# A change to a kernel

A Trainium2 kernel in raw Bass. Each change is traced through the code before it is run; then its result is given, and at the end why.

## The inputs

From the reference program:

~~~python
D_MODEL = 1024
BATCH = 1
SEQ = 512
DEPTH = 4
DEC_BATCH = 8
DEC_SEQ = 4
PAST_LEN = 256
PAGE_SIZE = 128
N_MIXERS = 3
N_HG_LAYERS = (DEPTH + 2) // 3
N_AT_LAYERS = (DEPTH + 1) // 3
N_RW_LAYERS = DEPTH // 3
HG_HEADS = 8
HG_DK = 128
HG_DV = D_MODEL // HG_HEADS
HG_FDIM = HG_HEADS * HG_DK
HG_CHUNK = 64
HG_F_MIN = 1e-30
AT_HEADS = 8
AT_HD = D_MODEL // AT_HEADS // 2
AT_QBLK = 128
SUBLN_EPS = 1e-5
RW_HEAD = 64
RW_HEADS = D_MODEL // RW_HEAD
RW_DECAY_LORA = 64
RW_AAA_LORA = 64
RW_GATE_LORA = 128
RW_GN_EPS = 64e-5
D_FF = 256 * ((8 * D_MODEL + 3 * 256 - 1) // (3 * 256))
RMS_EPS = 1e-6
kernel_name = 'hybrid_hgrn2_diffattn_rwkv7_decode_step'
~~~

The reference program's inputs, by name, type and shape:

~~~text
x_prompt: float32 [1, 512, 1024]
x_sample: float32 [8, 4, 1024]
cache_k: float32 [1, 20, 128, 8, 128]
cache_v: float32 [1, 20, 128, 8, 128]
page_table: int32 [8, 2]
state_hgrn: float32 [2, 8, 8, 128, 128]
state_rwkv: float32 [1, 8, 16, 64, 64]
state_shift: float32 [1, 8, 1024]
norm_mix: float32 [4, 1024]
norm_ffn: float32 [4, 1024]
final_norm: float32 [1024]
ffn_w_in: float32 [4, 1024, 5632]
ffn_w_out: float32 [4, 2816, 1024]
hg_w_in: float32 [2, 1024, 4096]
hg_lb_raw: float32 [4, 1024]
hg_norm: float32 [2, 1024]
hg_w_out: float32 [2, 1024, 1024]
at_w_in: float32 [1, 1024, 3072]
at_lam: float32 [1, 4, 64]
at_subln: float32 [1, 128]
at_w_out: float32 [1, 1024, 1024]
rw_mix: float32 [1, 6, 1024]
rw_w_rkv: float32 [1, 3, 1024, 1024]
rw_w0: float32 [1, 1024]
rw_w1: float32 [1, 1024, 64]
rw_w2: float32 [1, 64, 1024]
rw_a0: float32 [1, 1024]
rw_a1: float32 [1, 1024, 64]
rw_a2: float32 [1, 64, 1024]
rw_g1: float32 [1, 1024, 128]
rw_g2: float32 [1, 128, 1024]
rw_k_k: float32 [1, 1024]
rw_k_a: float32 [1, 1024]
rw_r_k: float32 [1, 16, 64]
rw_ln_w: float32 [1, 1024]
rw_ln_b: float32 [1, 1024]
rw_w_o: float32 [1, 1024, 1024]
~~~

## The kernel

This version passes the check below. Parts that the changes do not touch are left out, as marked.

~~~python
import math
from contextlib import ExitStack
import numpy as np
import concourse.bass as bass
from concourse import mybir
F32 = mybir.dt.float32
I32 = mybir.dt.int32
F32R = mybir.dt.float32r
ALU = mybir.AluOpType
ACT = mybir.ActivationFunctionType
AX = mybir.AxisListType
D = 1024
P = 128
KC = D // P
NP_TOK = 512
NB, TB = 8, 4
NS_TOK = NB * TB
NT = NP_TOK + NS_TOK
# ... lines 19 to 26 left out
HEADS = 8
CH = 128
NCH = NP_TOK // CH
LEVELS = 8
# ... lines 31 to 44 left out
V_MIX, V_FFN, V_FIN, V_HG, V_RWMIX = 0, 4, 8, 9, 11
# ... lines 46 to 61 left out
def constants():
# ... lines 63 to 112 left out
    up, low, inc = same & (sb_ < sa), same & (sb_ > sa), same & (sb_ <= sa)
# ... lines 114 to 145 left out
    for layer in range(depth):
# ... lines 147 to 153 left out
def build(nc, T, depth=DEPTH):
    UB = unit_bases(depth)
    with ExitStack() as ctx:
        def sb(name, shape, dt=F32):
            return ctx.enter_context(nc.sbuf_tensor(name, shape, dt))
        S = Semaphores(nc, ctx)
# ... lines 160 to 163 left out
        O = sb("o", [P, KC * NT])
# ... lines 165 to 178 left out
        arena_t = sb("arena", [P, ARENA])
        PS = ctx.enter_context(nc.psum_tensor("ps", [P, 8, 512], F32))
        x3 = X[:, :].rearrange("p (c t) -> p c t", c=KC)
        h3 = H[:, :].rearrange("p (c t) -> p c t", c=KC)
        o3 = O[:, :].rearrange("p (c t) -> p c t", c=KC)
        vec3 = vec[:, :].rearrange("p (v c) -> p v c", v=NV)
        def const(name, rows=P):
            o, w = CO[name]
            return consts[0:rows, o:o + w]
# ... lines 188 to 198 left out
        hh, hl = (ar.take(KC * NT) for _ in range(2))
# ... lines 200 to 212 left out
        nm_acc = ar.take(NT)
        nm_sq = [ar.take(NT) for _ in range(2)]
# ... lines 215 to 217 left out
        hg_v, hg_gs = ar.take(NT + NS_TOK), ar.take(NT)
        hg_f, hg_q, hg_qp, hg_ks = (ar.take(w) for w in (NT, NT, NT, NT + NS_TOK))
# ... lines 220 to 223 left out
        hg_vt, hg_vts = ar.take(NP_TOK), ar.take(P)
# ... lines 225 to 318 left out
        for layer in range(depth):
# ... lines 320 to 323 left out
        def nth(name):
            return norms.index(name)
# ... lines 326 to 340 left out
        def _(sp):
# ... lines 342 to 369 left out
            def attention_units(layer):
# ... lines 371 to 389 left out
                sp.wait_ge(S("norm_rms"), nth(norm_name(layer, "m")) + 1)
# ... lines 391 to 399 left out
                with sp.Fori(2, HEADS - 1) as h:
# ... lines 401 to 413 left out
            def rwkv_units(layer):
                src, base = T[f"w_mix{layer}"], UB[layer, "mix"]
# ... lines 416 to 430 left out
            for layer in range(depth):
# ... lines 432 to 434 left out
                elif layer == LAYER_RW:
                    rwkv_units(layer)
                else:
                    units(T[f"w_mix{layer}"], D, UB[layer, "mix"], 0, 4 * HEADS, layer == 0)
# ... lines 439 to 450 left out
        def _(pe):
# ... lines 452 to 461 left out
            def norm(name, a):
                pe.wait_ge(S("norm_acc"), sums(name) + KC - 1)
                for hf in range(2):
                    mm = pe.matmul(PS[:, 2 * a + hf, 0:HALF], const("ones"), nm_acc[:, hf * HALF:(hf + 1) * HALF],
                                   start=True, stop=True)
                mm.then_inc(S("norm_ssq"), 1)
            def norm_part(squares, a, first):
                for hf in range(2):
                    mm = pe.matmul(PS[:, 2 * a + hf, 0:HALF], const("ones"), squares[:, hf * HALF:(hf + 1) * HALF],
                                   start=first, stop=not first, skip_group_check=True)
                return mm
            def folded(name):
                for last in range(2):
                    if last:
                        pe.wait_ge(S("norm_sq"), KC * nth(name) + KC)
                    else:
                        pe.wait_ge(S("norm_acc"), sums(name) + KC - 2)
                    src = nm_sq[(KC - 1) % 2] if last else nm_acc
                    for q in range(4):
                        mm = pe.matmul(PS[q * 32:(q + 1) * 32, 0, 0:NT // 4], const("ones")[:, 0:32],
# ... lines 482 to 484 left out
                for q in range(4):
                    rows = slice(q * 32, (q + 1) * 32)
                    mm = pe.matmul(PS[:, 4 + q, 0:NT // 4], const("ones")[rows, :], rstd[rows, 0:NT // 4], start=True, stop=True)
# ... lines 488 to 496 left out
            def feed_forward(layer):
# ... lines 498 to 506 left out
                for s in range(2):
                    unit0, block0 = 2 * HU * layer + HU * s, FC * layer + FU * s
                    def up(i, par, begin=False):
# ... lines 510 to 514 left out
                        for g in range(2):
                            pe.wait_ge(S("ff_wl"), i * 4 + (unit0 + 2 * par + g + 1))
                            if begin and not s and par and g:
                                pe.wait_ge(S("norm_rms"), nth(name) + 1)
# ... lines 519 to 524 left out
                    with pe.Fori(1, FU // 2) as i:
# ... lines 526 to 529 left out
                    with pe.Fori(0, KC // 2) as i:
# ... lines 531 to 534 left out
            def hgrn(layer):
                L = "hg_"
                j = layer // 3
                before = ("dr_v", "dr_g", "dr_f", "dr_q")
                def project(h, first, last, head0=False):
                    for n in range(first, last):
                        k, c = n // KC, n % KC
                        if c == 0:
                            pe.wait_ge(S(L + before[k]), h + 1)
                            pe.wait_ge(S(L + "wl"), h * 4 + (KC * j + k + 1))
                        if head0 and k == 0:
                            pe.wait_ge(S(L + "hl"), 2 * KC * j + c + 1)
                        mm = block_product(k % 2, k % 2, c, hh, hl, c == 0, c == KC - 1)
                        if c == KC - 1:
                            mm.then_inc(S("unit_done"), 1)
                def level_products(n, bank, c, keys, queries):
                    if n < SMALL:
                        for ts in hg_blocks:
                            mm = pe.matmul(PS[ts, bank, c * TILE:(c + 1) * TILE], keys[:, ts], queries[:, ts], start=True, stop=True)
                        return mm
                    w = 1 << (n - 1)
                    for t in range(0, P, 2 * w):
# ... lines 557 to 575 stand in the diff
                            ahead(3 if n in (1, 4) else 2)
                        pe.wait_ge(S(L + "lvl"), h * (LEVELS + 1) + n + 1)
                        q = hg_q if n == 0 else hg_qp
                        for c in range(NCH):
                            mm = level_products(n, 4 + n % 2, c, hg_ks[:, c * P:(c + 1) * P], q[:, c * P:(c + 1) * P])
                        if n <= 2:
# ... lines 582 to 599 stand in the diff
                        mm = pe.matmul(PS[:, 5, c * P:(c + 1) * P], hg_kt[:, c * P:(c + 1) * P],
                                       hg_vt[:, c * P:(c + 1) * P], start=True, stop=True)
                    mm.then_inc(S(L + "kv_mm"), 1)
                    pe.wait_ge(S(L + "vx"), h + 1)
                    for g in range(2):
                        rows = slice(g * NS_TOK, (g + 1) * NS_TOK)
# ... lines 606 to 611 stand in the diff
                        rows = slice(b % 4 * NS_TOK, (b % 4 + 1) * NS_TOK)
                        pe.matmul(PS[rows, 5, P:2 * P], hg_qx[:, b * NS_TOK:(b + 1) * NS_TOK], hg_s0[:, b * P:(b + 1) * P],
                                  start=b < 4, stop=b > 4, skip_group_check=True)
                    pe.matmul(PS[0:NS_TOK, 5, P:2 * P], hg_ats[0:NS_TOK, :], hg_vts[0:NS_TOK, :], start=False, stop=True,
                              skip_group_check=True).then_inc(S(L + "smp_mm"), 1)
                    for c in range(NCH):
                        cs = slice(c * P, (c + 1) * P)
# ... lines 619 to 631 stand in the diff
                    if c == KC - 1:
                        mm.then_inc(S("unit_done"), 1)
                project(j * HEADS, 0, KC, head0=True)
                if layer == 0:
                    pe.wait_ge(S("consts_in"), 16 * NCONST_LOADS)
# ... lines 637 to 644 stand in the diff
                pe.wait_ge(S(L + "out"), HEADS * (j + 1) + 1)
                norm_part(nm_acc, 2, True)
                out_block(0, KC - 1)
                pe.wait_ge(S("norm_sq"), KC * nth(name_o) + KC)
                norm_part(nm_sq[0], 2, False).then_inc(S("norm_ssq"), 1)
                out_block(1, KC - 1)
                for m in range(2, KC):
                    if m == 2:
                        pe.wait_ge(S("norm_rms"), nth(name_o) + 1)
                    if m == 3:
                        pe.wait_ge(S(L + "state"), HEADS * (j + 1) + 1)
                    for c in range(KC):
                        out_block(m, c)
# ... lines 658 to 667 left out
            def attention(layer):
                ident = const("ident")
                def keys(h, first, last, x_in=False):
                    for c in range(first, last):
# ... lines 672 to 677 left out
                        mm = block_product(1, 0, c, hh, hl, c == 0, c == KC - 1)
                    if last == KC:
                        mm.then_inc(S("unit_done"), 1)
                def queries(h, first, last, head0=False):
                    for c in range(first, last):
# ... lines 683 to 686 left out
                        mm = block_product(0, 1, c, hh, hl, c == 0, c == KC - 1)
                    if last == KC:
                        mm.then_inc(S("unit_done"), 1)
                def values(h, first, last, more):
                    for c in range(first, last):
# ... lines 692 to 694 left out
                        mm = block_product(0, 2, c, hh, hl, c == 0, c == KC - 1)
                    if last == KC:
                        mm.then_inc(S("unit_done"), 2 if more else 1)
                def out_block(m, c):
                    if c == 0:
                        if m < 4:
                            pe.wait_ge(S(("at_vt_ev", "at_ev_k", "at_scored", "at_o_ev")[m]),
                                       (HEADS, HEADS, 5 * HEADS + 1, HEADS + 1)[m])
                        else:
                            pe.wait_ge(S("at_x"), m + 1)
                        pe.wait_ge(S("at_wl"), 3 * HEADS + m + 1)
                    if m < 2:
                        pe.wait_ge(S("at_hl"), KC + c + 1)
                    mm = block_product(m % 4, m % 2, c, hh, hl, c == 0, c == KC - 1)
                    if c == KC - 1:
                        mm.then_inc(S("unit_done"), 1)
                def mix(h, more):
                    done = [0]
                    def ahead(n, out):
                        for _ in range(n if more else out):
                            b = done[0]
                            if more:
                                (keys, queries)[b // KC](h + 1, b % KC, b % KC + 1)
                            else:
                                out_block(1 - b // (KC - 1), b % (KC - 1))
                            done[0] += 1
                    def scores(n):
                        qb = NCH - 1 - n
# ... lines 723 to 731 left out
                    def turn(n):
                        if n == 0:
                            pe.wait_ge(S("at_o_ev"), h + 1)
                        else:
                            pe.wait_ge(S("at_pt_ev"), h * NCH + n)
                        pe.wait_ge(S("at_mixed"), h * NCH + n + 1)
                        for kb in range(NCH - n):
                            ks = slice(kb * P, (kb + 1) * P)
                            mm = pe.transpose(PS[:, 6, ks], at_p[n % 2][0][:, ks], ident)
                        mm.then_inc(S("at_pt_mm"), 1)
                    def weigh(n):
                        qb = NCH - 1 - n
                        pe.wait_ge(S("at_pt_ev"), h * NCH + n + 1)
# ... lines 745 to 758 left out
                    ahead(1, 0)
                    turn(0)
                    scores(3)
                    ahead(2, 0)
                    pe.wait_ge(S("at_ev_v"), h + 1)
                    for c in range(NCH):
                        pe.transpose(PS[:, 0, c * P:(c + 1) * P], at_v[:, c * P:(c + 1) * P], ident)
                    pe.transpose(PS[0:NS_TOK, 1, 0:P], at_v[:, NP_TOK:NT], ident).then_inc(S("at_vt_mm"), 1)
                    turn(1)
                    ahead(2, 0)
# ... lines 769 to 780 left out
                    ahead(1, 2)
                    weigh(1)
                    ahead(1, 2)
                    turn(3)
                    weigh(2)
                    ahead(1, 2)
                    weigh(3)
                    ahead(2, 2)
                    pe.wait_ge(S("at_pt_ev"), (h + 1) * NCH)
# ... lines 790 to 800 left out
                    ahead(2, 2)
# ... lines 802 to 813 left out
                    ahead(4, 4)
# ... lines 815 to 832 left out
            def rwkv(layer):
                base = UB[layer, "mix"]
                ident, blocks = const("ident"), const("blocks")
# ... lines 836 to 941 left out
                def turn(h, k):
# ... lines 943 to 950 left out
                    bank = 3 - k % 2
# ... lines 952 to 1035 left out
                def pair(h):
# ... lines 1037 to 1111 left out
                    for c in range(1, N2):
# ... lines 1113 to 1116 left out
                        bank, at = 4 + c % 2, c // 2 * C2
# ... lines 1118 to 1142 left out
                def out_block(m, c):
                    if c == 0:
                        if m < 4:
                            pe.wait_ge(S(("rw_g_ev", "rw_o_ev", "rw_gn_ev", "rw_state")[m]),
                                       (HEADS, HEADS, upto(GN_EV, "rt", HEADS - 1), HEADS)[m])
                        else:
                            pe.wait_ge(S("rw_x"), m + 1)
                        pe.wait_ge(S("rw_wl"), 3 * HEADS + m + 1)
                    if m < 2:
                        pe.wait_ge(S("rw_hl"), 3 * KC + c + 1)
                    mm = block_product((0, 3, 1, 2)[m % 4], m % 3, c, hh, hl, c == 0, c == KC - 1)
                    if c == KC - 1:
                        mm.then_inc(S("unit_done"), 1)
# ... lines 1156 to 1178 left out
                for m in range(2):
                    for c in range(KC - 1):
                        out_block(m, c)
                out_block(0, KC - 1)
                out_block(1, KC - 1)
                for m in range(2, KC):
                    for c in range(KC):
                        out_block(m, c)
# ... lines 1187 to 1191 left out
        def _(act):
            def square(name, src, c):
                if c > 2:
                    act.wait_ge(S("norm_acc"), sums(name) + c - 2)
                act.activation(nm_sq[c % 2] if c else nm_acc, src[:, c, :], ACT.Square).then_inc(S("norm_sq"), 1)
            def root(name, a):
                act.wait_ge(S("norm_ssq"), nth(name) + 1)
                act.activation(halves(rstd[:, :]), acc(a), ACT.Sqrt, scale=1.0 / D, bias=scratch[:, 0:1])\
                   .then_inc(S("norm_rms"), 1)
            def folded_root(name):
                act.wait_ge(S("norm_ssq"), nth(name) + 1)
                act.activation(rstd[:, 0:NT // 4], PS[:, 0, 0:NT // 4], ACT.Sqrt, scale=1024.0 / D, bias=scratch[:, 1:2])\
                   .then_inc(S("norm_rms"), 1)
            def high(L, gain, src, dst, c):
                act.activation(dst[:, c * NT:(c + 1) * NT], src[:, c, :], ACT.Copy, scale=vec3[:, gain, c:c + 1])\
                   .then_inc(S(L + "hh"), 1)
            def done(ubase, i, k):
                act.wait_ge(S("unit_done"), i * 4 + (ubase + k + 1))
            def hg_split(layer, h, n):
                base = UB[layer, "mix"] - 4 * HEADS * (layer // 3)
# ... lines 1212 to 1214 left out
            def at_split(layer, h, n):
                u = UB[layer, "mix"] + n
                act.wait_ge(S(f"slot_in{u % 4}"), h * 16 + 16 * (u // 4 + 1))
                act.activation(wh3[n][:, 0:D], ring[:, u % 4 * SLOT:u % 4 * SLOT + D], ACT.Copy).then_inc(S("at_wh"), 1)
            def rw_split(layer, n):
                u = UB[layer, "mix"] + n
# ... lines 1221 to 1228 left out
            def after_mixer(layer, c):
                x_sem, x0 = x_ready(layer, "m")
                act.wait_ge(S(x_sem), x0 + c + 1)
                high("ff_", V_FFN + layer, x3, ff_hh, c)
            def after_feed_forward(layer, c):
                x_sem, x0 = x_ready(layer, "f")
                act.wait_ge(S(x_sem), x0 + c + 1)
                if layer + 1 < depth and (layer + 1) % 3 == 0:
                    high("hg_", V_MIX + layer + 1, x3, hh, c)
                    if c >= KC - 2:
                        hg_split(layer + 1, (layer + 1) // 3 * HEADS, c - (KC - 2))
                if layer + 1 == LAYER_AT:
                    high("at_", V_MIX + layer + 1, x3, hh, c)
# ... lines 1242 to 1246 left out
            def feed_forward(layer):
                base = UB[layer, "ff"]
                for s in range(2):
# ... lines 1250 to 1268 left out
                    with act.Fori(1, FU // 2) as i:
# ... lines 1270 to 1279 left out
            def hgrn(layer):
                L = "hg_"
                j = layer // 3
                base = UB[layer, "mix"] - 4 * HEADS * j
                name_o = norm_name(layer, "o")
                def raw(h, k, first=False):
                    done(base, h, k)
                    hg_split(layer, h, k + 2)
                    if first and k == 0:
                        root(norm_name(layer, "m"), 2)
                    if k == 0:
                        act.wait_ge(S(L + "dr_f"), h + 1)
                        act.activation(hg_sgn, hg_sgp, ACT.Sigmoid, scale=-1.0)
                        act.activation(hg_sgp, hg_sgp, ACT.Sigmoid).then_inc(S(L + "ev_f"), 1)
                    if k == 1:
                        act.wait_ge(S(L + "dr_q"), h + 1)
                        act.activation(hg_qs, hg_qr, ACT.Sigmoid).then_inc(S(L + "ev_q"), 1)
# ... lines 1297 to 1312 stand in the diff
                                       hg_atc[ts, :].rearrange("p (c t) -> p c t", c=NCH), ACT.Copy)
# ... lines 1314 to 1334 stand in the diff
                    if m < KC - 2:
                        hg_split(layer, (j + 1) * HEADS, m + 2)
                    else:
                        ff_split(layer, 0, m - (KC - 2), D)
                    if m == 0:
                        root(name_o, 2)
                    after_mixer(layer, m)
                    square(norm_name(layer, "f"), x3, m)
            def attention(layer):
                base = UB[layer, "mix"]
# ... lines 1345 to 1353 left out
                def out_high(c):
                    act.activation(hh[:, c * NT:(c + 1) * NT], o3[:, c, :], ACT.Copy).then_inc(S("at_hh"), 1)
                def mix(h, more):
                    def probs(n):
                        keys = (NCH - n) * P
                        act.wait_ge(S("at_maxed"), h * NCH + n + 1)
# ... lines 1360 to 1363 left out
                    def turned(n):
                        keys = (NCH - n) * P
                        act.wait_ge(S("at_pt_mm"), h * NCH + n + 1)
                        if n > 1:
                            act.wait_ge(S("at_pv_mm"), h * NCH + n - 1)
                        act.activation(at_at[n % 2][:, 0:keys], PS[:, 6, 0:keys], ACT.Copy).then_inc(S("at_pt_ev"), 1)
                    def square_sum(n, bank, at):
                        act.activation(at_sq, PS[:, bank, at * P:(at + 1) * P], ACT.Square, accum_out=c_ssq[:, n:n + 1])
# ... lines 1372 to 1406 left out
                    act.wait_ge(S("at_pv_mm"), (h + 1) * NCH)
                    for qb in range(NCH):
# ... lines 1409 to 1413 left out
                    for half in range(2):
                        square_sum(NCH + half, 6, half)
# ... lines 1416 to 1424 left out
                with act.Fori(0, HEADS - 1) as h:
                    mix(h, True)
                mix(HEADS - 1, False)
# ... lines 1428 to 1435 left out
            def rwkv(layer):
                base = UB[layer, "mix"]
                folded_root(norm_name(layer, "m"))
                rw_split(layer, 1)
                def high_part(src, c):
                    act.activation(hh[:, c * NT:(c + 1) * NT], of_pair(src, c), ACT.Copy).then_inc(S("rw_hh"), 1)
# ... lines 1442 to 1472 left out
                def turned(h, k):
                    s = h % 2
                    act.wait_ge(S("rw_tm_mm"), upto(TM, TM[k], h))
                    bank = 3 - k % 2
                    if k < 4:
                        last = act.activation((rw_vtm, rw_ztm, rw_kptm, rw_bptm)[k], PS[:, bank, :], ACT.Copy)
                    else:
                        for rows, hd in zip(rw_rows, rw_heads):
                            act.activation(rw_tms[s][rows, 0:2 * HD], PS[rows, bank, 0:2 * HD], ACT.Copy)
                            last = act.activation(rw_tms[s][hd, 2 * HD:3 * HD], PS[hd, bank, 2 * HD:3 * HD], ACT.Copy)
# ... lines 1483 to 1518 left out
                def pair(h):
                    s, n, g = h % 2, h + 1, h - 1
                    more, former = n < HEADS, g >= 0
                    def state(c):
# ... lines 1523 to 1632 left out
                for m in range(KC):
# ... lines 1634 to 1636 left out
                    elif m >= KC - 2:
# ... lines 1638 to 1640 left out
            for c in range(KC):
# ... lines 1642 to 1645 left out
                high("hg_", V_MIX, x3, hh, c)
# ... lines 1647 to 1654 left out
        def _(dve):
            def factor(name):
                dve.wait_ge(S("norm_rms"), nth(name) + 1)
                dve.reciprocal(rstd[:, :], rstd[:, :])
                dve.drain()
            def folded_factor(name):
                dve.wait_ge(S("norm_rms"), nth(name) + 1)
# ... lines 1662 to 1666 left out
            def add_squares(name, c):
                if c:
                    dve.wait_ge(S("norm_sq"), KC * nth(name) + c + 1)
                    dve.drain()
                    dve.tensor_tensor(nm_acc, nm_acc, nm_sq[c % 2], ALU.add).then_inc(S("norm_acc"), 1)
            def low(L, count, gain, src, hi, lo, c):
                cs = slice(c * NT, (c + 1) * NT)
                dve.wait_ge(S(L + "hh"), count + c + 1)
                dve.scalar_tensor_tensor(lo[:, cs], src[:, c, :], vec3[:, gain, c:c + 1], hi[:, cs].bitcast(F32),
                                         ALU.mult, ALU.subtract).then_inc(S(L + "hl"), 1)
            def hg_rest(layer, h, n):
                k = (UB[layer, "mix"] + n) % 4
                dve.wait_ge(S("hg_wh"), h * 4 + (KC * (layer // 3) + n + 1))
                dve.tensor_tensor(wl[n % 2][:, 0:D], ring[:, k * SLOT:k * SLOT + D],
                                  wh[n % 2][:, 0:D].bitcast(F32), ALU.subtract).then_inc(S("hg_wl"), 1)
            def at_rest(layer, h, n):
                u = UB[layer, "mix"] + n
# ... lines 1684 to 1686 left out
            def rw_rest(layer, n):
                u = UB[layer, "mix"] + n
# ... lines 1689 to 1696 left out
            def after_mixer(layer, c):
                low("ff_", KC * layer, V_FFN + layer, x3, ff_hh, ff_hl, c)
                add_squares(norm_name(layer, "f"), c)
            def after_feed_forward(layer, c):
                if layer + 1 < depth and (layer + 1) % 3 == 0:
                    j = (layer + 1) // 3
                    low("hg_", 2 * KC * j, V_MIX + layer + 1, x3, hh, hl, c)
                    if c >= KC - 2:
                        hg_rest(layer + 1, j * HEADS, c - (KC - 2))
                if layer + 1 == LAYER_AT:
                    low("at_", 0, V_MIX + layer + 1, x3, hh, hl, c)
# ... lines 1708 to 1716 left out
            def feed_forward(layer):
                base = UB[layer, "ff"]
                for s in range(2):
# ... lines 1720 to 1745 left out
                    with dve.Fori(1, FU // 2) as i:
# ... lines 1747 to 1750 left out
                    for m in range(KC):
                        dve.wait_ge(S("unit_done"), base + n0 + m + 1)
                        xm = halves(X[:, m * NT:(m + 1) * NT])
                        dve.tensor_tensor(xm, xm, acc(2 + m % 2), ALU.add).then_inc(S("ff_x"), 1)
# ... lines 1755 to 1758 left out
            def hgrn(layer):
# ... lines 1760 to 1762 left out
                base = UB[layer, "mix"] - 4 * HEADS * j
                def evict(h, k):
                    dst, drained = ((hg_sgp, "dr_f"), (hg_qr, "dr_q"), (hg_v[:, 0:NT], "dr_v"), (hg_gs, "dr_g"))[k]
                    dve.drain()
                    dve.wait_ge(S("unit_done"), h * 4 + (base + k + 1))
                    last = dve.tensor_tensor(halves(dst), acc(k % 2), halves(rstd[:, :]), ALU.mult)
                    if k == 2:
                        last = dve.tensor_tensor(hg_v[:, NT:NT + NS_TOK], PS[:, 1, HALF - NS_TOK:HALF], rstd[:, NP_TOK:NT], ALU.mult)
                    last.then_inc(S(L + drained), 1)
# ... lines 1772 to 1776 left out
                oml = lbt[:, 0:KC]
                dve.tensor_scalar(oml, lb, -1.0, 1.0, ALU.mult, ALU.add)
                hg_rest(layer, j * HEADS, 2)
                factor(norm_name(layer, "m"))
                dve.memset(nm_acc, 0.0)
                for k in range(4):
# ... lines 1783 to 1789 stand in the diff
                    dve.wait_ge(S(L + "ev_f"), h + 1)
                    dve.wait_ge(S(L + "ev_q"), h + 1)
                    dve.tensor_scalar(hg_ks[:, 0:NT], hg_sgn, scratch[:, 1:2], None, ALU.mult)
                    dve.tensor_tensor(hg_q, hg_qs, hg_qr, ALU.mult).then_inc(S(L + "lvl"), 1)
# ... lines 1794 to 1813 stand in the diff
                            qv = hg_qp[:, 0:size].rearrange("p (m a b) -> p m a b", a=2, b=blk)
                            kv = hg_ks[:, 0:size].rearrange("p (m a b) -> p m a b", a=2, b=blk)
                            dv = dprev[:, 0:size // blk].rearrange("p (m a) -> p m a", a=2)
                            dn = hg_d[:, doff:doff + m]
                            doff += m
# ... lines 1819 to 1822 left out
                            if n < LEVELS - 1:
                                queries()
                            dve.tensor_tensor(kv[:, :, 0, :], kv[:, :, 0, :],
                                              dv[:, :, 1:2].to_broadcast([P, m, blk]), ALU.mult).then_inc(S(L + "lvl"), 1)
                            if n == LEVELS - 1:
# ... lines 1828 to 1830 left out
                            if n == 3:
                                dve.tensor_copy(hg_ks[:, NT:NT + NS_TOK], hg_ks[:, NP_TOK:NT])
                                dve.tensor_copy(hg_qx.rearrange("p (b c) -> p b c", b=NB)[:, :, 0:TB],
                                                hg_qp[:, NP_TOK:NT].rearrange("p (b t) -> p b t", b=NB))
# ... lines 1835 to 1838 left out
                        at3 = hg_at.rearrange("p (c t) -> p c t", c=NCH)
                        if n < SMALL:
                            cp = dve.copy_predicated(
                                hg_atc.rearrange("p (c t) -> p c t", c=NCH),
                                hg_mask[:, n * TILE:(n + 1) * TILE].unsqueeze(1).to_broadcast([P, NCH, TILE]),
                                PS[:, 4 + n % 2, 0:NCH * TILE].rearrange("p (c t) -> p c t", c=NCH))
                        else:
                            w = 1 << (n - 1)
                            for t in range(0, P, 2 * w):
                                cp = dve.tensor_copy(at3[t:t + w, :, t + w:t + 2 * w],
                                                     PS[t:t + w, 4 + n % 2, 0:NCH * w].rearrange("p (c t) -> p c t", c=NCH))
                        if n == LEVELS - 1:
                            cp.then_inc(S(L + "at"), 1)
                        if more and n in (3, 6):
# ... lines 1853 to 1860 stand in the diff
                    for c in range(1, NCH):
                        dve.drain()
                        st = dve.scalar_tensor_tensor(hg_s[:, c * P:(c + 1) * P], hg_s[:, (c - 1) * P:c * P],
                                                      dprev[:, c:c + 1], PS[:, 5, c * P:(c + 1) * P], ALU.mult, ALU.add)
# ... lines 1865 to 1870 stand in the diff
                    dve.tensor_tensor(O[:, bass.ds((h - j * HEADS) * NT + NP_TOK, NS_TOK)], PS[:, 5, 0:NS_TOK],
                                      hg_gs[:, NP_TOK:NT], ALU.mult).then_inc(S(L + "out"), 1)
                    if not more:
                        low(L, 2 * KC * j + KC, V_HG + j, o3, hh, hl, KC - 1)
                    for b in range(NB):
                        bs = slice(b * P, (b + 1) * P)
# ... lines 1877 to 1889 stand in the diff
                        hg_rest(layer, (j + 1) * HEADS, m + 2)
                    else:
                        ff_rest(layer, 0, m - (KC - 2), D)
                    if m == 0:
                        factor(name_o)
                    dve.wait_ge(S("unit_done"), UB[layer, "out"] + m + 1)
                    dve.tensor_tensor(halves(hg_f), acc(m % 4), halves(rstd[:, :]), ALU.mult)
                    dve.drain()
                    xm = X[:, m * NT:(m + 1) * NT]
                    dve.tensor_tensor(xm, xm, hg_f, ALU.add).then_inc(S(L + "x"), 1)
                    after_mixer(layer, m)
                dve.wait_ge(S(L + "st_free"), HEADS * (j + 1) + 1)
            def add_rows(L, h, base, d, accs, layer=None):
                if layer is not None:
                    ff_rest(layer, 0, 0, D)
                for m in range(KC):
# ... lines 1906 to 1910 left out
                    dve.tensor_tensor(xm, xm, acc(accs[m % len(accs)]), ALU.add).then_inc(S(L + "x"), 1)
                    if layer is not None and m:
                        low("ff_", KC * layer, V_FFN + layer, x3, ff_hh, ff_hl, m - 1)
                if layer is not None:
                    low("ff_", KC * layer, V_FFN + layer, x3, ff_hh, ff_hl, KC - 1)
# ... lines 1916 to 1918 left out
            def attention(layer):
                base = UB[layer, "mix"]
# ... lines 1921 to 1932 left out
                dve.tensor_scalar(c_nlam, c_nlam, -LAM_INIT, None, ALU.add)
# ... lines 1934 to 1936 left out
                dist = const("dist")
# ... lines 1938 to 1951 left out
                def mix(h, more):
                    def biased(n):
                        keys, par = (NCH - n) * P, n % 2
                        dve.wait_ge(S("at_score_mm"), h * NCH + n + 1)
                        sb_ = at_sb[par].rearrange("p (c k) -> p c k", c=2)[:, :, 0:keys]
                        dve.scalar_tensor_tensor(sb_, dist[:, NP_TOK - keys:].unsqueeze(1).to_broadcast([P, 2, keys]), c_slope,
                                                 PS[:, 4:6, 0:keys], ALU.mult, ALU.add).then_inc(S("at_scored"), 1)
# ... lines 1959 to 1962 left out
                    def mixed(n):
                        keys, par = (NCH - n) * P, n % 2
                        p0, p1 = (at_p[par][c][:, 0:keys] for c in range(2))
                        dve.wait_ge(S("at_probs"), h * NCH + n + 1)
# ... lines 1967 to 1971 left out
                        dve.scalar_tensor_tensor(p0, p1, c_rl[par][:, 1:2], p0, ALU.mult, ALU.add).then_inc(S("at_mixed"), 1)
# ... lines 1973 to 1977 left out
                    def out_low(c):
                        cs = slice(c * NT, (c + 1) * NT)
                        dve.wait_ge(S("at_hh"), KC + c + 1)
                        dve.tensor_tensor(hl[:, cs], O[:, cs], hh[:, cs].bitcast(F32), ALU.subtract).then_inc(S("at_hl"), 1)
# ... lines 1982 to 2005 left out
                    dve.scalar_tensor_tensor(ss, at_const("bs").rearrange("p (c k) -> p c k", c=2), c_slope, PS[:, 4:6, 0:KEYS],
                                             ALU.mult, ALU.add).then_inc(S("at_scored"), 1)
# ... lines 2008 to 2030 left out
                    for n0, n1, bank in ((0, NCH, 7), (NCH, NCH + 2, 6)):
                        last = dve.tensor_tensor(at_os[:, n0 * P:n1 * P].rearrange("p (n v) -> p n v", v=P),
                                                 PS[:, bank, 0:(n1 - n0) * P].rearrange("p (n v) -> p n v", v=P),
# ... lines 2034 to 2037 left out
                    else:
                        out_low(KC - 1)
                        for m in range(KC):
# ... lines 2041 to 2046 left out
                            dve.tensor_tensor(xm, xm, acc(m % 4), ALU.add).then_inc(S("at_x"), 1)
# ... lines 2048 to 2052 left out
                dve.scalar_tensor_tensor(c_sign, signs[:, 1:2], c_nlam, signs[:, 0:1], ALU.mult, ALU.add)
                with dve.Fori(0, HEADS - 1) as h:
                    mix(h, True)
                mix(HEADS - 1, False)
                dve.wait_ge(S("at_kv_free"), HEADS)
            def rwkv(layer):
# ... lines 2059 to 2065 left out
                def lvl(n, upper, rows=slice(0, P), w=C2):
# ... lines 2067 to 2073 left out
                def low_part(src, k, c):
                    cs = slice(c * NT, (c + 1) * NT)
                    dve.wait_ge(S("rw_hh"), KC * k + c + 1)
                    dve.tensor_tensor(hl[:, cs], of_pair(src, c), hh[:, cs].bitcast(F32), ALU.subtract).then_inc(S("rw_hl"), 1)
# ... lines 2078 to 2119 left out
                def ends(n):
# ... lines 2121 to 2123 left out
                    for dst, src in ((rw_bc[s], rw_k2[s]), (rw_kn[s], rw_be[s])):
                        dve.tensor_tensor(chunks(dst[:, 0:NP_TOK], N2, C2), chunks(src[:, 0:NP_TOK], N2, C2),
                                          pc.to_broadcast([P, N2, C2]), ALU.mult)
                        last = dve.tensor_tensor(chunks(dst[:, NP_TOK:NT], NB, TB), chunks(src[:, NP_TOK:NT], NB, TB),
# ... lines 2128 to 2148 left out
                def sample_masked(n):
                    o = CO["masks32"][0]
                    dve.wait_ge(S("rw_mat_mm"), upto(MAT, "smp", n))
                    for rows, at, end in [(rows, 0, 3) for rows in rw_rows] + [(hd, 4, 5) for hd in rw_heads]:
                        last = dve.tensor_tensor(rw_ms[n % 2][rows, at * NS_TOK:end * NS_TOK],
# ... lines 2154 to 2156 left out
                def sample_first_level(h):
# ... lines 2158 to 2167 left out
                    dve.tensor_tensor(rw_xts[s][rows, :], eye, rw_xts[s][rows, :], ALU.add).then_inc(S("rw_s_inv"), 1)
                def sample_second_level(h):
                    s = h % 2
                    dve.wait_ge(S("rw_smp_mm"), upto(SMP_MM, "xy", h))
                    for rows in rw_rows:
                        last = dve.tensor_tensor(rw_xts[s][rows, :], rw_xts[s][rows, :], PS[rows, 5, NS_TOK:2 * NS_TOK], ALU.add)
# ... lines 2174 to 2177 left out
                def sample_state(h):
# ... lines 2179 to 2183 left out
                    dve.tensor_tensor(rw_st0[s], rw_st0[s], PS[:, 5, :], ALU.add).then_inc(S("rw_state"), 1)
                def centred(g):
                    o = halves(of_pair(rw_R, g))
                    dve.wait_ge(S("rw_gn_mm"), upto(GN_MM, "mu", g))
                    dve.scalar_tensor_tensor(o, acc(1), -1.0 / HD, o, ALU.mult, ALU.add).then_inc(S("rw_oc"), 1)
# ... lines 2189 to 2201 left out
                def pair(h):
# ... lines 2203 to 2238 left out
                    dve.tensor_tensor(r, r, two_banks(6, 1), ALU.add).then_inc(S("rw_rd"), 1)
# ... lines 2240 to 2344 left out
                for m in range(KC):
# ... lines 2346 to 2351 left out
                    dve.tensor_tensor(xm, xm, acc((0, 3, 1, 2)[m % 4]), ALU.add).then_inc(S("rw_x"), 1)
                    after_mixer(layer, m)
                dve.wait_ge(S("rw_sh_out"), 16)
            def lower_bounds():
                raw = vec[:, V_LB * KC:(V_LB + 4) * KC]
# ... lines 2357 to 2399 left out
        def _(pool):
# ... lines 2401 to 2404 left out
            def hgrn(layer):
                L = "hg_"
                j = layer // 3
                with pool.Fori(j * HEADS, (j + 1) * HEADS) as h:
                    pool.dma_start(hg_s0, T["hg_s0"][bass.ds(h, 1), :, :].rearrange("a p n -> (a p) n"))\
                        .then_inc(S(L + "s0_in"), 16)
                    pool.wait_ge(S(L + "state"), h + 1 + 1)
# ... lines 2412 to 2414 left out
                    pool.dma_start(T["hg_po"][bass.ds(h, 1), :, :].rearrange("a p n -> (a p) n"),
                                   hg_s[:, (NCH - 1) * P:NCH * P]).then_inc(S(L + "st_out"), 16)
# ... lines 2417 to 2477 left out
            for layer in range(depth):
                if layer == 1:
                    pool.wait_ge(S("ff_x"), 2 * KC * layer + CREDITS["ff_x"])
                    pool.wait_ge(S("norm_rms"), nth(norm_name(layer, "m")) + 1)
# ... lines 2482 to 2505 left out
    for layer in range(depth):
# ... lines 2507 to 2565 left out
~~~

## The check

Each version is built for the chip and then run in the instruction-level simulator with its race detector on. The run must end, and the outputs must be finite and agree with the reference within bounds. A version can fail by a data race, a semaphore race, a deadlock, NaN or inf, wrong values, a read of memory that it has not written, or a refusal by the build. The simulator fills memory that was never written with NaN and refuses most reads of bytes that still belong to an earlier tile.

## Change 1, to the kernel above

~~~diff
--- before.py
+++ after.py
@@ -557,19 +557,24 @@
                         mm = pe.matmul(PS[t:t + w, bank, c * w:(c + 1) * w], keys[:, t:t + w], queries[:, t + w:t + 2 * w],
                                        start=True, stop=True)
                     return mm
-                def mix(h, more):
+                def value_turn(h, bank):
+                    for c in range(NCH):
+                        pe.transpose(PS[:, bank, c * P:(c + 1) * P], hg_v[:, c * P:(c + 1) * P], const("ident"))
+                    pe.transpose(PS[0:2 * NS_TOK, bank + 1, 0:P], hg_v[:, NP_TOK:NT + NS_TOK], const("ident")).then_inc(S(L + "vt_mm"), 1)
+                def mix(h, more, hand=False):
                     done = [0]
                     def ahead(n):
                         if more:
                             project(h + 1, done[0], done[0] + n)
                             done[0] += n
                     ahead(3)
-                    pe.wait_ge(S(L + "dr_v"), h + 1 + 1)
-                    pe.wait_ge(S(L + "state"), h + 1)
-                    for c in range(NCH):
-                        pe.transpose(PS[:, 6, c * P:(c + 1) * P], hg_v[:, c * P:(c + 1) * P], const("ident"))
-                    pe.transpose(PS[0:2 * NS_TOK, 7, 0:P], hg_v[:, NP_TOK:NT + NS_TOK], const("ident")).then_inc(S(L + "vt_mm"), 1)
-                    ahead(3)
+                    if more:
+                        pe.wait_ge(S(L + "dr_v"), h + 1 + 1)
+                        pe.wait_ge(S(L + "state"), h + 1)
+                        value_turn(h, 6)
+                        ahead(3)
+                    else:
+                        pe.wait_ge(S(L + "state"), h + 1)
                     pe.wait_ge(S(L + "vt_ev"), h + 1)
                     for n in range(LEVELS):
                         if n:
@@ -582,18 +587,20 @@
                             mm = pe.matmul(PS[0:NS_TOK, 7 - n % 2, 0:NS_TOK], hg_ks[:, NP_TOK:NT],
                                            q[:, NP_TOK:NT], start=True, stop=True)
                         mm.then_inc(S(L + "lvl_mm"), 1)
-                        if not more and n:
-                            out_block(0, n - 1)
-                            if n > 1:
-                                out_block(1, n - 2)
+                        if not more:
+                            for m, c in {3: ((0, 0),), 4: ((0, 1),), 5: ((0, 2),), 6: ((1, 0),), 7: ((1, 1), (0, 3))}.get(n, ()):
+                                out_block(m, c)
+                            if n == 1:
+                                project(h, 4 * KC - 2, 4 * KC)
                     ahead(1)
-                    if not more:
-                        out_block(1, KC - 2)
                     pe.wait_ge(S(L + "lvl"), (h + 1) * (LEVELS + 1))
                     for c in range(NCH):
                         pe.transpose(PS[:, 6, c * P:(c + 1) * P], hg_ks[:, c * P:(c + 1) * P], const("ident"))
                     pe.transpose(PS[0:2 * NS_TOK, 7, 0:P], hg_ks[:, NP_TOK:NT + NS_TOK], const("ident")).then_inc(S(L + "kt_mm"), 1)
                     ahead(1)
+                    if not more:
+                        out_block(1, 2)
+                        out_block(1, 3)
                     pe.wait_ge(S(L + "kt_ev"), h + 1)
                     pe.wait_ge(S(L + "at"), h + 1)
                     for c in range(NCH):
@@ -606,6 +613,10 @@
                         mm = pe.matmul(PS[:, 6 + g, :], hg_kts[rows, :], hg_vx[rows, :], start=True, stop=True)
                     mm.then_inc(S(L + "kvs_mm"), 1)
                     ahead(2)
+                    if not more:
+                        out_block(0, 4)
+                        out_block(1, 4)
+                        out_block(0, 5)
                     pe.wait_ge(S(L + "s"), h + 1)
                     pe.wait_ge(S(L + "s0_in"), h * 16 + 16)
                     for b in range(NB):
@@ -619,13 +630,25 @@
                         pe.matmul(PS[:, 4, cs], hg_vt[:, cs], hg_at[:, cs], start=True, stop=c == 0)
                         if c:
                             pe.matmul(PS[:, 4, cs], hg_s[:, (c - 1) * P:c * P], hg_qp[:, cs], start=False, stop=True)
+                    if not more:
+                        out_block(1, 5)
                     pe.wait_ge(S(L + "smp_ev"), h + 1)
                     pe.matmul(PS[:, 5, 0:NS_TOK], hg_os, const("stack"), start=True, stop=True).then_inc(S(L + "o_mm"), 1)
-                    ahead(6)
+                    if hand:
+                        pe.wait_ge(S(L + "dr_v"), h + 2 + 1)
+                        value_turn(h + 1, 0)
+                        ahead(4)
+                    else:
+                        ahead(6)
+                    if not more:
+                        out_block(0, 6)
+                        out_block(1, 6)
                 def out_block(m, c):
                     if c == 0:
                         pe.wait_ge(S(L + "x"), m + KC * j + 1)
                         pe.wait_ge(S(L + "wl"), 4 * HEADS * (j + 1) + KC * j + m + 1)
+                        if m == 1:
+                            pe.wait_ge(S(L + "dr_g"), HEADS * (j + 1) + 1)
                     if m == 0:
                         pe.wait_ge(S(L + "hl"), 2 * KC * j + KC + c + 1)
                     mm = block_product(m % 4, m % 2, c, hh, hl, c == 0, c == KC - 1)
@@ -637,8 +660,9 @@
                 norm(norm_name(layer, "m"), 2)
                 project(j * HEADS, KC, 4 * KC)
                 pe.wait_ge(S("norm_rms"), nth(norm_name(layer, "m")) + 1)
-                with pe.Fori(j * HEADS, (j + 1) * HEADS - 1) as h:
+                with pe.Fori(j * HEADS, (j + 1) * HEADS - 2) as h:
                     mix(h, True)
+                mix((j + 1) * HEADS - 2, True, hand=True)
                 mix((j + 1) * HEADS - 1, False)
                 name_o = norm_name(layer, "o")
                 pe.wait_ge(S("norm_acc"), sums(name_o) + KC - 1)
@@ -1297,16 +1321,23 @@
                     if k == 3:
                         act.wait_ge(S(L + "dr_g"), h + 1 + 1)
                         act.activation(hg_gs, hg_gs, ACT.Sigmoid).then_inc(S(L + "ev_g"), 1)
-                def mix(h, more):
+                def value_turned(h, bank):
                     act.wait_ge(S(L + "vt_mm"), h + 1)
-                    act.activation(hg_vt, PS[:, 6, :], ACT.Copy)
-                    act.activation(hg_vts[0:2 * NS_TOK, :], PS[0:2 * NS_TOK, 7, 0:P], ACT.Copy).then_inc(S(L + "vt_ev"), 1)
-                    if more:
+                    act.activation(hg_vt, PS[:, bank, :], ACT.Copy)
+                    act.activation(hg_vts[0:2 * NS_TOK, :], PS[0:2 * NS_TOK, bank + 1, 0:P], ACT.Copy).then_inc(S(L + "vt_ev"), 1)
+                def mix(h, more, hand=False):
+                    if more:
+                        value_turned(h, 6)
                         raw(h + 1, 0)
                         raw(h + 1, 1)
                     else:
-                        for c in range(KC - 1):
+                        for c in range(2):
                             high(L, V_HG + j, o3, hh, c)
+                        act.wait_ge(S(L + "lvl_mm"), h * LEVELS + 1)
+                        for c in range(2, KC - 2):
+                            high(L, V_HG + j, o3, hh, c)
+                        raw(h, 3)
+                        high(L, V_HG + j, o3, hh, KC - 2)
                     act.wait_ge(S(L + "lvl"), h * (LEVELS + 1) + SMALL + 2)
                     for ts in hg_blocks:
                         act.activation(hg_at[ts, :].rearrange("p (c t) -> p c t", c=NCH)[:, :, ts],
@@ -1314,21 +1345,26 @@
                     act.wait_ge(S(L + "kt_mm"), h + 1)
                     act.activation(hg_kt, PS[:, 6, :], ACT.Copy)
                     act.activation(hg_kts[0:2 * NS_TOK, :], PS[0:2 * NS_TOK, 7, 0:P], ACT.Copy).then_inc(S(L + "kt_ev"), 1)
+                    if hand:
+                        raw(h + 1, 2)
                     act.wait_ge(S(L + "smp_mm"), h + 1)
                     act.activation(hg_os, PS[:, 5, P:2 * P], ACT.Copy).then_inc(S(L + "smp_ev"), 1)
-                    if more:
+                    if hand:
+                        value_turned(h + 1, 0)
+                    elif more:
                         raw(h + 1, 2)
                     act.wait_ge(S(L + "out"), h + 1 + 1)
                     if not more:
                         high(L, V_HG + j, o3, hh, KC - 1)
                     act.wait_ge(S("norm_acc"), h + (sums(name_o) - j * HEADS))
                     act.activation(nm_sq[0], O[:, bass.ds((h - j * HEADS) * NT, NT)], ACT.Square).then_inc(S("norm_sq"), 1)
-                    if more:
+                    if more and not hand:
                         raw(h + 1, 3)
                 for k in range(4):
                     raw(j * HEADS, k, True)
-                with act.Fori(j * HEADS, (j + 1) * HEADS - 1) as h:
+                with act.Fori(j * HEADS, (j + 1) * HEADS - 2) as h:
                     mix(h, True)
+                mix((j + 1) * HEADS - 2, True, hand=True)
                 mix((j + 1) * HEADS - 1, False)
                 for m in range(KC):
                     act.wait_ge(S("unit_done"), UB[layer, "out"] + m + 1)
@@ -1783,7 +1819,7 @@
                     evict(j * HEADS, k)
                     if k < 2:
                         hg_rest(layer, j * HEADS, k + 3)
-                def mix(h, more):
+                def inputs(h):
                     dve.tensor_copy(scratch[:, 1:2], lbt[:, bass.ds(h - j * HEADS, 1)])
                     dve.tensor_copy(scratch[:, 3:4], lbs[:, bass.ds(h + (layer - j) * KC, 1)])
                     dve.drain()
@@ -1794,20 +1830,33 @@
                     dve.tensor_scalar(hg_f, hg_sgp, scratch[:, 1:2], scratch[:, 3:4], ALU.mult, ALU.add)
                     dve.drain()
                     dve.tensor_scalar(hg_f, hg_f, F_MIN, None, ALU.max)
+                def decayed_queries():
+                    dve.tensor_tensor(hg_qp, hg_q, hg_f, ALU.mult).then_inc(S(L + "lvl"), 1)
+                def spread_values(h):
                     dve.wait_ge(S(L + "vt_ev"), h + 1)
                     dve.tensor_tensor(
                         hg_vx[0:2 * NS_TOK, :].rearrange("p (b v) -> p b v", b=NB // 2),
                         hg_vts[0:2 * NS_TOK, :].unsqueeze(1).to_broadcast([2 * NS_TOK, NB // 2, P]),
                         const("bmask", 2 * NS_TOK)[:, 0:NB // 2].unsqueeze(2).to_broadcast([2 * NS_TOK, NB // 2, P]),
                         ALU.mult).then_inc(S(L + "vx"), 1)
-                    hg_rest(layer, h + 1, 1)
+                def add_head(h):
+                    dve.wait_ge(S("norm_sq"), h + (KC * nth(name_o) - j * HEADS + 1))
+                    dve.tensor_tensor(nm_acc, nm_acc, nm_sq[0], ALU.add).then_inc(S("norm_acc"), 1)
+                def mix(h, more, hand=False):
+                    if more:
+                        inputs(h)
+                        spread_values(h)
+                        hg_rest(layer, h + 1, 1)
+                    else:
+                        dve.drain()
+                        decayed_queries()
                     dprev, doff = hg_f, 0
                     for n in range(LEVELS):
                         dve.drain()
                         dve.wait_ge(S(L + "lvl_mm"), h * LEVELS + n + 1)
-                        if n == 0:
-                            dve.tensor_tensor(hg_qp, hg_q, hg_f, ALU.mult).then_inc(S(L + "lvl"), 1)
-                        else:
+                        if n == 0 and more:
+                            decayed_queries()
+                        if n:
                             size = NT if n <= 2 else NP_TOK
                             blk = 1 << (n - 1)
                             m = size // (2 * blk)
@@ -1853,8 +1902,17 @@
                             hg_rest(layer, h + 1, 1 + n // 3)
                         if more and n in (2, 5):
                             evict(h + 1, n // 3)
-                        if not more and n < KC - 1:
-                            low(L, 2 * KC * j + KC, V_HG + j, o3, hh, hl, n)
+                        if not more:
+                            if n in (2, 3, 4, 6):
+                                low(L, 2 * KC * j + KC, V_HG + j, o3, hh, hl, n - 2 if n < 6 else 3)
+                            if n == 2:
+                                evict(h, 3)
+                            if n == 5:
+                                hg_rest(layer, h + 1, 1)
+                    if not more:
+                        spread_values(h)
+                        add_head(h - 1)
+                        low(L, 2 * KC * j + KC, V_HG + j, o3, hh, hl, 4)
                     dve.wait_ge(S(L + "kv_mm"), h + 1)
                     dve.wait_ge(S(L + "st_free"), h + 1)
                     st = dve.tensor_copy(hg_s[:, 0:P], PS[:, 5, 0:P])
@@ -1865,6 +1923,12 @@
                     st.then_inc(S(L + "s"), 1)
                     if more:
                         evict(h + 1, 2)
+                    else:
+                        for c in (5, 6):
+                            low(L, 2 * KC * j + KC, V_HG + j, o3, hh, hl, c)
+                    if hand:
+                        inputs(h + 1)
+                        hg_rest(layer, h + 1, 4)
                     dve.wait_ge(S(L + "ev_g"), h + 1)
                     dve.wait_ge(S(L + "o_mm"), h + 1)
                     dve.tensor_tensor(O[:, bass.ds((h - j * HEADS) * NT, NP_TOK)], PS[:, 4, :], hg_gs[:, 0:NP_TOK], ALU.mult)
@@ -1877,13 +1941,13 @@
                         st = dve.scalar_tensor_tensor(hg_s0[:, bs], hg_s0[:, bs], ds_[:, b:b + 1],
                                                       PS[:, 6 + b // 4, (b % 4) * P:(b % 4 + 1) * P], ALU.mult, ALU.add)
                     st.then_inc(S(L + "state"), 1)
-                    if more:
+                    if more and not hand:
                         hg_rest(layer, h + 1, 4)
-                        dve.wait_ge(S("norm_sq"), h + (KC * nth(name_o) - j * HEADS + 1))
-                        dve.tensor_tensor(nm_acc, nm_acc, nm_sq[0], ALU.add).then_inc(S("norm_acc"), 1)
+                        add_head(h)
                         evict(h + 1, 3)
-                with dve.Fori(j * HEADS, (j + 1) * HEADS - 1) as h:
+                with dve.Fori(j * HEADS, (j + 1) * HEADS - 2) as h:
                     mix(h, True)
+                mix((j + 1) * HEADS - 2, True, hand=True)
                 mix((j + 1) * HEADS - 1, False)
                 for m in range(KC):
                     if m < KC - 2:
~~~

### Trace

1. The diff, hunk by hunk.
 - PE: `value_turn(h, bank)` is factored out, with banks 6/7 or 0/1. In the last head it is no longer issued inside `mix`, and its `dr_v` wait goes with it.
 - PE levels, last head: new out_block schedule, plus `project(h, 4 * KC - 2, 4 * KC)` at n=1.
 - PE tail: out_blocks spread out. With `hand`, there is a `dr_v` wait, `value_turn(h + 1, 0)` and `ahead(4)`. out_block m=1 gains a `dr_g` wait.
 - PE, ACT and DVE: the Fori loops are one trip shorter, with a peeled `hand` mix for head 6 (j=0).
 - ACT: `value_turned`, a split `high` sequence, `raw(h, 3)` in the last head, and `raw(h+1, 2)` earlier under `hand`.
 - DVE: `inputs`, `decayed_queries`, `spread_values` and `add_head` are split out and moved. `evict(h, 3)`, `low` and `hg_rest` move in the last head.

2. Projection count for head 7, issued from mix 6. The unchanged level line gives 2 per level n=1..7 plus one extra at n=1 and n=4, so 16. The sum is 3+3+16+1+1+2 = 26, then `ahead(4)` makes 30. The last mix does 30 and 31, which are k=3, c=6 and 7. All 32 are issued once, and c=7 increments `unit_done`. Unit v ends at index 23, in the `ahead(1)` after the key transposes. Unit g chunks 0 and 1 (24, 25) fall in `ahead(2)`, and chunks 2..5 in `ahead(4)`.

3. Credits implied by the passing waits. `project` waits `dr_v >= h+1` for head h's f, while `raw` waits `dr_g >= h+1+1` for head h's own g. So `dr_v` and `dr_g` carry one credit, and so do `state` and `out`. `dr_f`, `dr_q`, `lvl` and `lvl_mm` carry none.

4. Is bank 0 free for `value_turn(7, 0)`? Unit v accumulated in acc(0), banks 0/1. PE waits `dr_v >= 6+2+1 = 9`, which is credit 1 plus heads 0..7, so `evict(7,2)` has read both banks and written both ranges of `hg_v`. The 512 columns fill bank 0, and 64 rows by 128 columns go to bank 1. The next writer of banks 0/1 is `out_block(0,0)` at n=3 of the last mix, after `wait_ge(S(L + "vt_ev"), h + 1)`. ACT's copies are finished by then, so no collision.

5. Does ACT overwrite `hg_vt`/`hg_vts` too early? `value_turned(7,0)` waits `vt_mm >= 8`. That increment sits on a transpose issued after head 6's matmuls reading `hg_vt` and `hg_vts`; the Trainium skill says matmuls start and complete in program order on TensorE. DVE's `spread_values(6)` read of `hg_vts` precedes the `vx` that PE waited for. Closed.

6. Does the early `inputs(7)` in mix 6 destroy live data? It writes `scratch`, `hg_ks[:, 0:NT]`, `hg_q` and `hg_f`.
 - PE last reads `hg_ks` of head 6 in the key transposes, before `kv_mm`, which DVE has already waited for.
 - PE reads `hg_q` only at n=0.
 - `hg_f` starts as `dprev`; later decays are slices `hg_d[:, doff:doff + m]`. The definition of `ds_` is left out. The visible structure puts post-level decays in `hg_d`, which `inputs` does not touch.
 - `ev_f` and `ev_q` for 7 come from `raw(7,0)` and `raw(7,1)`, earlier on ACT.
 - `lvl` becomes 7·9+1 = 64 only after PE passed its 63 wait.

7. `decayed_queries` before level 0's wait in head 7. It writes `hg_qp`, while PE level 0 reads `hg_q`. Head 6's last read of `hg_qp` is before `o_mm`, which DVE waited for. The new `dve.drain()` orders the reads of `hg_q` and `hg_f` behind `inputs`. Levels add 64 and 65, then n=1..7 reach 72 = 8·9, the final PE wait. The later in-place changes still wait for `lvl_mm`.

8. Is `hh` overwritten while g of head 7 still needs it? This is the sharpest question.
 - c=0,1: `high` runs after `value_turned(7,0)`. `vt_mm` follows projection indices 24 and 25, so those reads are done.
 - c=2..5: ACT waits `lvl_mm >= 57`. PE's level 0 of head 7 follows `ahead(4)`, which held exactly c=2..5.
 - c=6: after `raw(h, 3)`, whose `done` waits for unit g.
 - c=7: after `out`.
 
 `hl` chunk c is written by `low` only after `hh` counts chunk c, so it inherits the same order.

9. `evict(7,3)` at DVE n=2: PE's two remaining products are issued at n=1, before level 2, so `unit_done` arrives. acc(1) is banks 2/3, reused by `out_block(1,0)` at n=6 after `dr_g >= 9`. `hg_gs` of head 6 was read by DVE's O products earlier. ACT's sigmoid waits `dr_g >= 9` and raises `ev_g` to 8, needed by DVE only after the levels. `rstd` is still the mixer norm, since `root(name_o)` comes later.

10. Weights. DVE's `hg_rest(7,4)` in mix 6 writes wl[0] and waits for the split inside `raw(7,2)`. Under `hand` that stands before ACT's `smp_mm` wait and needs only unit v (index 23, before PE waits for `s`). Unit v is then finished with wl[0]. At n=5, `hg_rest(8,1)` writes wl[1] after `raw(7,3)` saw g complete. The `hg_wl` order is 33 then 34 for j=0, which out_block 0 and 1 wait for.

11. Output blocks. m=0 takes c=0,1,2 at n=3,4,5, c=3 at n=7, then 4,5,6. m=1 takes 0 at n=6, 1 at n=7, then 2,3,4,5,6, each behind the m=0 block of the same c, which carries the `hl` wait. The tail then adds c=7 to both, so no chunk is missed or doubled.

12. Deadlock search.
 - Mix 6: DVE raises `s`, evicts v, runs `inputs` and `hg_rest`, then waits `o_mm`. PE raises `o_mm` after `smp_ev` and before its `dr_v` wait. ACT gives `smp_ev` before `value_turned`. No cycle.
 - Last mix: DVE's low 0 needs only early `hh`. low 1 and 2 come at n=3,4 and low 3 at n=6, each before the PE block that waits for it. PE's `out_block(0,5)` stands before its `s` wait and needs `low(5)`, which follows DVE's `s`; that needs only `kv_mm`, already issued, and `st_free`, raised elsewhere. PE's `vx` wait follows `kv_mm`, while `spread_values` precedes DVE's `kv_mm` wait.

13. Norm sums. ACT's square of head 6 waits for six adds, done in mixes 0..5. `add_head(6)` now runs in the last mix with `h - 1`, waiting for the seventh square. ACT's square of head 7 waits for seven adds, so `nm_sq[0]` is not overwritten early. The PE tail's `KC - 1` adds match.

14. Banks 4..7 at the start of head 7. PE keeps `wait_ge(S(L + "state"), h + 1)`, so DVE has finished reading banks 4 and 5 for O and 6 and 7 for sample states before level 0 writes banks 4 and 7. The dropped `dr_v` wait has moved to the hand-over in step 4.

15. Forecast: no fault appears in the printed lines. The riskiest new access is the early overwrite of `hh`, closed by `act.wait_ge(S(L + "lvl_mm"), h * LEVELS + 1)` for chunks 2..5 and by `raw(h, 3)` for chunk 6. What remains open is in omitted lines, chiefly the home of `ds_`. The version is expected to pass.

Verdict before the run: it passes the check (chance of passing: 86 in 100).

### Result

The version passed the check. It also gave the right result on a Trainium2 chip.

## Why change 1 passed

A near version failed with a data race:

~~~text
RaceCondition: Single-core race (core 0)
READ(arena) without proper synchronization with prior op WRITE(arena) which is DVE instruction #507, but this READ is only synchronized with DVE instructions through #506.
Prior Instruction I-21226 : DVE TensorScalarPtr out=[dt.float32@arena_set+17632:[[29104, 128], [1, 544]]] in=[dt.float32@arena_set+17632:[[29104, 128], [1, 544]], 0.000000000000000000000000000001] op0=AluOpType.max reverse0=False op1=AluOpType.bypass reverse1=False apply_transpose=False is_tensor_scalar_addr=False is_scalar_tensor_tensor=False is_tensor_tensor_scan=False negate_second_output=False 
[cut]
~~~

From that version to this one:

~~~diff
--- before.py
+++ after.py
@@ -1849,4 +1849,5 @@
                         hg_rest(layer, h + 1, 1)
                     else:
+                        dve.drain()
                         decayed_queries()
                     dprev, doff = hg_f, 0
~~~

The easiest place to break is the handover of `hg_f` into the last head. `inputs` ends with `dve.tensor_scalar(hg_f, hg_f, F_MIN, None, ALU.max)` and no drain follows it there. Under `more`, the loop's own `dve.drain()` stands before `decayed_queries()` at n = 0. In the last head `decayed_queries()` comes ahead of the loop, so that drain is too late for it. The added `dve.drain()` in the `else` branch orders the read of `hg_f` behind the write.

The near version lacks only that line. Its message names the prior write: a DVE max with 1e-30 over 544 columns, which fits `F_MIN` and `hg_f` of width NT. The reader is cut off; it is likely `dve.tensor_tensor(hg_qp, hg_q, hg_f, ALU.mult)`, the first printed DVE read of `hg_f` after that write and the one the missing drain would cover.

The rule comes from the message and the code: issue order on DVE does not synchronise the read. The Trainium skill also says that the flush after each op does not make a same-engine read-after-write safe. It adds that one intervening DVE op removed its measured stale read, and several intervene here, so harm on the chip for the near version is unclear (not run).

The trace in hindsight. The forecast was right. Step 7 decided it: "The new `dve.drain()` orders the reads of `hg_q` and `hg_f` behind `inputs`." That is the line whose absence raced in the near version. Recounted, the numbers hold: 30 products issued ahead plus 2, `dr_v` 9, `lvl` 64 to 72, `lvl_mm` 57, `hg_wl` 33 and 34.



Step 6 rested on left-out lines for `ds_`; the clean run settles that doubt as far as the race detector and the values go. Step 15 put the early `hh` overwrite first as the riskiest access. That closure holds, but the near run shows the break at the `hg_f` handover that step 7 had already closed.

To carry over. When a vector-engine read is hoisted out of a loop whose first statement is a drain, check that an explicit drain, or a wait that covers the write, still stands between the read and the last write of its operand on the same engine, even when that write sits in the preceding peeled iteration.
